# A change to a kernel

A Trainium2 kernel in raw Bass. Each change is traced through the code before it is run; then its result is given, and at the end why.

## The inputs

From the reference program:

~~~python
D_MODEL = 1024
BATCH = 1
SEQ = 128
DEPTH = 2
DEC_BATCH = 1
DEC_SEQ = 256
PAST_LEN = 128
GRID_W = 64
N_ATTN_LAYERS = (DEPTH + 1) // 2
N_FOURIER_LAYERS = DEPTH // 2
HEAD_DIM = 64
ATTN_WIDTH = D_MODEL // 2
N_HEADS = ATTN_WIDTH // HEAD_DIM
N_KV_HEADS = N_HEADS // 4
KV_GROUPS = N_HEADS // N_KV_HEADS
KV_WIDTH = N_KV_HEADS * HEAD_DIM
WINDOW = 128
Q_BLOCK = 128
POOL_WINDOWS = (2, 4, 8, 16)
POOL_GROUPS = len(POOL_WINDOWS)
POOL_WIDTH = D_MODEL // 2
POOL_GROUP_DIM = POOL_WIDTH // POOL_GROUPS
MIX_IN_A = ATTN_WIDTH + 2 * KV_WIDTH + POOL_WIDTH
MIX_OUT_A = ATTN_WIDTH + POOL_WIDTH
FOURIER_GROUPS = 4
FOURIER_WIDTH = D_MODEL
FOURIER_GROUP_DIM = FOURIER_WIDTH // FOURIER_GROUPS
N_EXPERT_GROUPS = 4
EXPERTS_PER_GROUP = 4
N_EXPERTS = N_EXPERT_GROUPS * EXPERTS_PER_GROUP
TOP_K = 2
D_EXPERT = D_MODEL // 2
ROPE_THETA = 10000.0
EPS = 1e-6
NEG = -1e30
kernel_name = "hybrid_dit_window_pool_fourier_hmoe_step"
~~~

The reference program's inputs, by name, type and shape:

~~~text
x_prompt: float32 [1, 128, 1024]
x_sample: float32 [1, 256, 1024]
cache_k: float32 [1, 1, 128, 2, 64]
cache_v: float32 [1, 1, 128, 2, 64]
c: float32 [1, 1024]
c_ctx: float32 [1024]
ada_w: float32 [2, 1024, 6144]
ada_b: float32 [2, 6144]
norm_mix: float32 [2, 1024]
norm_ffn: float32 [2, 1024]
a_w_in: float32 [1, 1024, 1280]
a_q_norm: float32 [1, 64]
a_k_norm: float32 [1, 64]
a_sink: float32 [1, 8]
pool_w: float32 [1, 4, 128, 128]
pool_scale: float32 [1, 512]
a_w_out: float32 [1, 1024, 1024]
f_w_in: float32 [1, 1024, 1024]
f_w_out: float32 [1, 1024, 1024]
router_g_w: float32 [2, 1024, 4]
router_g_b: float32 [2, 4]
router_e_w: float32 [2, 1024, 16]
router_e_b: float32 [2, 16]
moe_w1: float32 [2, 16, 1024, 512]
moe_w3: float32 [2, 16, 1024, 512]
moe_w2: float32 [2, 16, 512, 1024]
~~~

## The kernel

This version passes the check below. Parts that the changes do not touch are left out, as marked.

~~~python
from contextlib import ExitStack
import concourse.bass as bass
from concourse import mybir
import numpy as np
F32 = mybir.dt.float32
F32R = mybir.dt.float32r
BF16 = mybir.dt.bfloat16
I32 = mybir.dt.int32
ALU = mybir.AluOpType
ACT = mybir.ActivationFunctionType
AX = mybir.AxisListType
P = 128
D = 1024
KT = D // P
L = 2
SEQ = 128
DEC = 256
TOK = SEQ + DEC
NT = TOK // P
# ... lines 20 to 30 left out
NE = 16
NG = 4
# ... lines 33 to 36 left out
FD = D // FG
HALF = 512
BLK = 64
PAIRS = 2 * TOK
NPAIR = NE // 2
QUAD = 4 * BLK
HIGH_SPLIT = 768
NQUAD = NE // 4
END_PARTS = [(0, HALF), (HALF, HALF + HALF // 2), (HALF + HALF // 2, D)]
NOV = (PAIRS - NE) // BLK
NTHR = -(-TOK // BLK) - 1
# ... lines 48 to 52 left out
SLOT = KT * HALF
ADA_C = 6 * D // HALF
# ... lines 55 to 61 left out
def constant_columns():
# ... lines 63 to 72 left out
    rows = {
        "iota": np.arange(QUAD),
        "desc": np.tile(np.arange(EPG, 0, -1), NG),
        "limit": BLK * np.arange(1, NTHR + 1),
        "tri": (np.arange(NE)[None, :] < np.arange(NE)[:, None]).astype(float).ravel(),
        "jrow": np.arange(NOV),
        "first": BLK * np.arange(NE),
        "shift": BLK * NE - BLK - BLK * np.arange(NE),
# ... lines 81 to 84 left out
def attention_columns():
# ... lines 86 to 90 left out
    for n, pos in enumerate((tok // GRID_W, tok % GRID_W)):
# ... lines 92 to 158 left out
        before = None
# ... lines 160 to 182 left out
def plan():
# ... lines 184 to 203 left out
    def project(l):
        for hh in range(2):
            for i in range(NT):
                t.add(("out", l, hh, i), "dve")
                if (hh, i) == (1, 1):
# ... lines 209 to 366 left out
def build(nc, x_prompt, x_sample, cache_k, cache_v, ada_w,
# ... lines 368 to 397 left out
    with ctx:
# ... lines 399 to 413 left out
        x = sb("x", [P, NT, D])
        h = sb("h", [P, NT, D])
        T = sb("T", [P, KT, TOK])
        Z = sb("Z", [P, 7424])
        gate_b = sb("gate_b", [P, 2, D])
        special = sb("special", [P, max(N_ATT, N_FOUR)])
        cst = sb("cst", [P, N_CONST])
        before_bf, ones_bf = (sb(f"{k}_bf", [P, P], BF16)[:, :] for k in ("before", "ones"))
        Ms = sb("Ms", [P, NT + 1, NE], BF16)
        ada_row = sb("ada_row", [P, 2, HALF])
# ... lines 424 to 438 left out
        stat = sb("stat", [P, 2, NT])
        first_squares = sb("first_squares", [P, 2, NT])
# ... lines 441 to 453 left out
        zeros = Z[:, at - P - HALF:at]
# ... lines 455 to 488 left out
        aT = zone(FC * 2 * BLK).rearrange("p (k s) -> p k s", k=FC)
# ... lines 490 to 493 left out
        zone(D - HIGH_SPLIT)
        S1 = special[:, 0:NT * QUAD].rearrange("p (t s) -> p t s", t=NT)
        assert at <= 7424
        h_low = sb_over("h_low", [P, NT, D], F32R, "h")
        high_in = NT * QUAD
        assert high_in + 2 * D + HIGH_SPLIT <= N_ATT
        h_high = [sb_over(f"h_high{t}", [P, D], F32R, "special", high_in + t * D) for t in range(2)]
        h_high.append(sb_over("h_high2", [P, HIGH_SPLIT], F32R, "special", high_in + 2 * D))
        h_high.append(sb_over("h_high3", [P, D - HIGH_SPLIT], F32R, "Z", high_at))
# ... lines 503 to 507 left out
        def high_pieces(t, hh):
            cuts = [HALF * hh, HALF * (hh + 1)]
# ... lines 510 to 514 left out
        scratch = special[:, 0:D]
# ... lines 516 to 548 left out
        ys = sb_over("ys", [P, 2, D], F32R, "T")
        Cs = sb_over("Cs", [P, 2, TOK], F32R, "T", 2 * D)
        wg = sb_over("wg", [P, D], F32, "T", D)
        row_weight = sb("row_weight", [P, 2, 2])
        gate_row = sb_over("gate_row", [P, 2, HALF], F32R, "ada_row")
# ... lines 554 to 565 left out
        banks = [ctx.enter_context(nc.psum_tensor(f"bank{i}", [P, HALF], F32)) for i in range(8)]
# ... lines 567 to 614 left out
        steps = ("sel_ready",
# ... lines 616 to 627 left out
                 "gated_out",
                 "down_high",
                 "down_out",
                 "back_full",
                 "back_out")
        pairs = [{k: sem(f"{k}_{l}") for k in steps} for l in range(L)]
        overs = [{k: sem(f"over_{k}_{l}") for k in steps + ("weights", "done")} for l in range(L)]
# ... lines 635 to 639 left out
        def in_halves(n):
# ... lines 641 to 643 left out
            return NS <= 6 * p + m < 3 * 6 or p == NPAIR - 1
        def late_count(n):
            return 16 * sum(in_halves(i) for i in range(n % NS, n + 1, NS))
        def last_use(n, half=1):
            if expert_item(n):
                l, p, m = expert_item(n)
                if m < 4:
                    return pairs[l]["up_full" if half else "up_half"], 2 * p + m // 2 + 1
                return pairs[l]["down_full"], 2 * p + half + 1 + (p == NPAIR - 1 and half)
# ... lines 653 to 655 left out
            for c, m in enumerate(N_WIN):
# ... lines 657 to 676 left out
        def store_tokens(e, i, a, b, backs):
            e.wait_ge(pairs[L - 1]["back_out"], (NPAIR - 1) * 2 * NT + backs)
# ... lines 679 to 681 left out
        def _(sp):
# ... lines 683 to 718 left out
            for n, src in enumerate(before0):
# ... lines 720 to 724 left out
            for l in range(L):
                n0, s, o = n_exp[l], pairs[l], overs[l]
                if l == 1:
                    for n, src in enumerate(before1):
# ... lines 729 to 750 left out
                for j in range(3 * 6, 6 * (NPAIR - 1)):
# ... lines 752 to 754 left out
                with sp.If(blocks > 0):
                    with sp.Fori(0, NOV) as j:
                        with sp.If(j < blocks):
                            sp.wait_ge(s["down_full"], 2 * (NPAIR - 1))
                            sp.wait_ge(o["done"], j + 1)
                            ex = sp.value_load(plan_i[0:1, bass.ds(j, 1)], min_val=0, max_val=NE - 1)
                            for m, w in enumerate((moe_w1, moe_w3, moe_w2)):
                                sp.dma_start(ring[:, m, :], w[l, bass.ds(ex, 1), :, :].rearrange("a p n -> p (a n)"))\
                                  .then_inc(o["weights"], 16)
                sp.wait_ge(o["done"], blocks + 1)
                p = NPAIR - 1
# ... lines 766 to 774 left out
            for i in range(NT):
                store_tokens(sp, i, 0, HALF, i + 1)
            for i in (0, 2):
                store_tokens(sp, i, HALF, D, 2 * NT + i + 1)
# ... lines 779 to 789 left out
        def _(act):
# ... lines 791 to 793 left out
            def rms(s, t):
# ... lines 795 to 798 left out
                act.activation(h[:, t, :], x[:, t, :], ACT.Square, accum_out=stat[:, 0, t:t + 1])
                act.drain()
                act.activation(stat[:, 1, t:t + 1], stat[:, 0, t:t + 1], ACT.Sqrt, scale=1.0 / D, bias=con("eps"))\
                   .then_inc(rms_ready, 1)
            def ada_product(n):
# ... lines 804 to 812 left out
                emptied_inc(act.activation(ada_row[:, n % 2, :], b[:, :], ACT.Copy))
            def ada_read(n):
                l, cc = ADA[n]
                if cc in GATE_CHUNKS:
# ... lines 817 to 819 left out
                    for k in range(2):
                        b = stage_bank(("gate", n, k), act)
                        emptied_inc(act.activation(gate_b[:, k, HALF * (cc % 2):HALF * (cc % 2 + 1)], b[:, :], ACT.Copy))
# ... lines 823 to 837 left out
            def first_affine(j, t):
# ... lines 839 to 846 left out
                if j % 2:
                    stage_bank(key, act)
                    emptied_inc(act.drain())
# ... lines 850 to 859 left out
            def high_part(l, i):
                for hh in range(2):
                    key = ("tokens", l, i, hh)
                    act.wait_ge(full, turn[key][1])
                    for a, e in high_pieces(i, hh):
                        last = act.activation(high(i, a, e), banks[turn[key][0]][:, a - HALF * hh:e - HALF * hh], ACT.Copy)
                    last.then_inc(h_high_out, 1)
            def exps(i, half):
# ... lines 868 to 870 left out
                for n in range(4):
                    pr = heads(i, 4 * half + n, 4 * half + n + 1)[:, 0, 0:w]
                    act.activation(pr, pr, ACT.Exp, bias=nmx[:, n:n + 1], accum_out=den[:, n:n + 1])
                act.activation(es, es, ACT.Exp).then_inc(p_exp, 1)
            def turned(i, half):
                w = SEQ if i == 0 else TOK
                for n in range(4 * half, 4 * half + 4):
                    b = stage_bank(("PT", i, n), act)
                    if NH * i + n >= 4:
                        act.wait_ge(pv_done, (NH * i + n) // 2 - 1)
                    emptied_inc(act.activation(PT[:, n % 4, 0:w], b[:, 0:w], ACT.Copy))
            def z_copy(cc, i):
                if turn[("z", cc, i)][2] == "act":
                    b = stage_bank(("z", cc, i), act)
                    w, a = W_IN_COLS[cc], sum(W_IN_COLS[:cc])
                    emptied_inc(act.activation(z[:, i, a:a + w], b[:, 0:w], ACT.Copy))
            act.wait_ge(small_in, loads[small_in])
            act.activation(rows_silu[:, :], rows[:, :], ACT.Silu).then_inc(cond_rows, 1)
            rms(0, 0)
            ada_product(0)
            rms(0, 1)
            rms(0, 2)
            first_affine(0, 1)
            for j in range(1, 4):
                ada_product(j)
                first_affine(j, 1)
            for cc in range(2):
                for i in range(NT):
                    z_copy(cc, i)
            act.wait_ge(dve_emptied, turn[("z", 1, 2)][3])
            act.wait_ge(act_emptied, turn[("z", 1, 1)][3])
            act.activation(sq[:, :, :], z[:, :, 0:QKW], ACT.Square).then_inc(qk_squares, 1)
            act.wait_ge(qk_sums, 1)
            act.activation(rsq, ssq, ACT.Sqrt, scale=1.0 / HD, bias=con("eps")).then_inc(qk_rms_ready, 1)
            for i in range(NT):
                z_copy(2, i)
            ada_product(4)
            for g in range(NPG + 1):
                if g < NPG:
                    b = stage_bank(("pool", g), act)
                    if g >= 2:
                        act.wait_ge(full, turn[("pooled", g - 2)][1])
                    emptied_inc(act.activation(pooled[:, g % 2, :], b[:, 0:TOK], ACT.Copy))
                if g > 0:
                    b = stage_bank(("pooled", g - 1), act)
                    emptied_inc(act.activation(T[:, 4 + g - 1, :], b[:, 0:TOK], ACT.Identity,
                                               scale=colv[:, R_PS + g - 1:R_PS + g]))
            ada_product(5)
            ada_read(4)
            ada_product(6)
            ada_read(5)
            b = stage_bank("kT", act)
            emptied_inc(act.activation(kT, b[:, 0:TOK + PAST], ACT.Copy))
            for cc in range(NH // 2):
                b = stage_bank(("qT", cc), act)
                emptied_inc(act.activation(qT[:, cc, :], b[:, 0:TOK], ACT.Copy))
            exps(0, 0)
            ada_product(7)
            exps(0, 1)
            ada_product(8)
            ada_product(9)
            turned(0, 0)
            exps(1, 0)
            ada_product(10)
            turned(0, 1)
            exps(1, 1)
            ada(11, 13)
            turned(1, 0)
            exps(2, 0)
            ada_product(13)
            ada(14, 16)
            turned(1, 1)
            exps(2, 1)
            ada_product(16)
            turned(2, 0)
            ada_product(17)
            turned(2, 1)
            def moe(l):
                def silu(s, p):
                    act.wait_ge(s["up_full"], 2 * p + 1)
                    act.activation(sil, psA[:, :], ACT.Silu).then_inc(s["silu_out"], 1)
                def comb_copy(s, p, b, w):
                    act.wait_ge(s["comb_full"], p + 1)
                    for k, (a, e) in enumerate(((0, SEQ), (SEQ, TOK))):
                        act.activation(weighted_rows[0:w, a:e], psK[0][0:w, a:e], ACT.Copy, accum_out=row_weight[0:w, b, k:k + 1])
                    act.activation(Cs[0:w, b, :], psK[0][0:w, 0:TOK], ACT.Sign).then_inc(s["comb_out"], 1)
# ... lines 957 to 966 stand in the diff
                    hidden_cols(s, p)
                s, o = pairs[l], overs[l]
                for step in range(4):
                    act.wait_ge(s["gathered"], step + 1)
                    act.activation(xT[:, 0, 2 * step:2 * step + 2, :], psX[step % 2][:, :].rearrange("p (k s) -> p k s", k=2),
                                   ACT.Copy).then_inc(s["x_cols"], 1)
                for p in range(NPAIR - 1):
                    pair(s, p, p % 2)
                    down_high(s, p, 2 * BLK)
                act.wait_ge(plan_ready, l + 1)
                blocks = act.value_load(plan_i[0:1, NOV:NOV + 1], min_val=0, max_val=NOV)
                with act.If(blocks > 0):
                    with act.Fori(0, NOV) as j:
                        with act.If(j < blocks):
                            act.wait_ge(o["up_full"], 2 * j + 1)
                            act.activation(sil, psA[:, :], ACT.Silu).then_inc(o["silu_out"], 1)
                            comb_copy(o, j, 0, BLK)
# ... lines 984 to 1002 stand in the diff
                    affine(2, 0)
                    affine(2, 1)
                    ada_product(21)
                    affine(2, 2)
                    ada_read(20)
                    ada_read(21)
                    for g in range(FG):
                        b = stage_bank(("uT", 2 * g + 1), act)
                        emptied_inc(act.activation(uT[:, 2 * g + 1, :], b[:, 0:TOK], ACT.Copy))
                    for g in range(FG):
                        for i in range(NT):
                            if turn[("v", i, g)][2] == "act":
                                b = stage_bank(("v", i, g), act)
                                emptied_inc(act.activation(v[:, i, g, :], b[:, 0:VW], ACT.Copy))
                    middle = banks[turn["fM"][0]]
                    def middle_out(g):
                        act.wait_ge(dve_emptied, turn[("fT", 2 * g)][3])
                        for half, row, _ in times(middle[32 * g:32 * g + 1, :], T[0:1, 2 * g + 1, :]):
                            last = act.activation(row, half, ACT.Copy)
                        last.then_inc(middle_out_done, 1)
                    for g in range(FG):
                        b = stage_bank(("fT", 2 * g + 1), act)
                        emptied_inc(act.activation(uT[:, 2 * g + 1, 0:CTX_T + LAT_T], b[:, 0:CTX_T + LAT_T], ACT.Copy))
                        if g > 0:
                            middle_out(g - 1)
                    stage_bank("fM", act)
                    middle_out(FG - 1)
                    emptied_inc(act.drain())
                norm_ffn_act(l)
                high_part(l, 1)
                act.wait_ge(params_in, loads[params_in])
                b = stage_bank(("logits", l), act)
                emptied_inc(act.activation(lrow, b[:, 0:TOK], ACT.Identity, bias=router_b[:, l:l + 1]))
                high_part(l, 2)
                n = LAST_GATE[l]
                act.wait_ge(g_shifted, 2 * l + 2)
                act.activation(eg, dg, ACT.Exp)
                act.activation(ee, de, ACT.Exp).then_inc(g_exp, 1)
                ada_product(n + 1)
                ada_read(n)
                ada_read(n + 1)
                if l == 0:
                    ada_product(20)
                moe(l)
                if l == 0:
                    act.wait_ge(sums_ready, 1)
                    act.dma_start(special[:, 0:N_FOUR], four_const).then_inc(special_in, 16)
            store_tokens(act, 1, HALF, D, 2 * NT + 2)
        @block.vector
        def _(dve):
            def settle():
                dve.drain()
            def emptied_inc(ins):
                ins.then_inc(dve_emptied, 1)
            def bc(ap, *shape):
                return ap.to_broadcast([P, *shape])
            def norm(s, t):
                dve.wait_ge(rms_ready, NT * s + t + 1)
                dve.reciprocal(stat[:, 0, t:t + 1], stat[:, 1, t:t + 1])
                settle()
                dve.tensor_scalar(h[:, t, :], x[:, t, :], stat[:, 0, t:t + 1], None, ALU.mult).then_inc(normed, 1)
            def affine(s, t):
                l, f = s // 2, s % 2
                b = stage_bank(("norm", s, t, 1), dve)
                c = min(t, 1)
                for k in range(4):
                    last = dve.tensor_scalar(T[:, 4 + k, t * P:(t + 1) * P], b[:, k * P:(k + 1) * P],
                                             mcol[:, l, f, 4 + k, 1, c:c + 1], mcol[:, l, f, 4 + k, 0, c:c + 1],
                                             ALU.mult, ALU.add)
                emptied_inc(last)
            def first_affine(j, t):
                key = ("norm", 0, t, j // 2)
                dve.wait_ge(full, turn[key][1])
                c = min(t, 1)
                for k in (2 * j, 2 * j + 1):
                    last = dve.tensor_scalar(T[:, k, t * P:(t + 1) * P], banks[turn[key][0]][:, k % 4 * P:(k % 4 + 1) * P],
                                             mcol[:, 0, 0, k, 1, c:c + 1], mcol[:, 0, 0, k, 0, c:c + 1], ALU.mult, ALU.add)
                last.then_inc(first_cols["dve"], 1)
                if j % 2:
                    stage_bank(key, dve)
                    emptied_inc(dve.drain())
# ... lines 1084 to 1108 left out
            def low_part(l, i):
                for hh in range(2):
                    dve.wait_ge(h_high_out, 2 * NT * l + 2 * i + hh + 1)
                    b = stage_bank(("tokens", l, i, hh), dve)
                    for a, e in high_pieces(i, hh):
                        last = dve.tensor_tensor(h_low[:, i, a:e], b[:, a - HALF * hh:e - HALF * hh], high(i, a, e), ALU.subtract)
                    emptied_inc(last)
            def gated_add(l):
                dve.wait_ge(act_emptied, turn[("gate", MIX_GATE[l] + 1, 1)][3])
                for hh in range(2):
                    for i in range(NT):
                        b = stage_bank(("out", l, hh, i), dve)
                        cs = slice(HALF * hh, HALF * (hh + 1))
                        n = NT * hh + i
                        gated = scratch[:, HALF * (n % 2):HALF * (n % 2 + 1)]
# ... lines 1124 to 1126 left out
                        if hh == 1:
# ... lines 1128 to 1161 left out
            def route(l):
                low_part(l, 1)
                b = stage_bank(("router", l), dve)
                parts = b[:, 0:TOK].rearrange("p (t q n) -> p t n q", t=NT, q=4)[:, :, 0:NG + NE, :]
                emptied_inc(dve.tensor_reduce(lg, parts, AX.X, ALU.add))
# ... lines 1167 to 1208 left out
                dve.tensor_scalar(ge, rank, float(BLK), float(BLK * NE), ALU.is_ge, ALU.mult)
# ... lines 1210 to 1216 left out
                one_hot(pairs[l], QUAD)
# ... lines 1218 to 1236 left out
                dve.scalar_tensor_tensor(off, ovb, float(BLK), con("shift"), ALU.mult, ALU.add)
# ... lines 1238 to 1240 left out
                dve.tensor_scalar(off, off, -float(BLK * NE), 1.0 / (BLK * NE), ALU.add, ALU.mult)
# ... lines 1242 to 1255 left out
                weighted(pairs[l], QUAD)
            def moe(l):
# ... lines 1258 to 1266 left out
                def weights_and_gates(s, p, b, w):
                    dve.wait_ge(s["comb_out"], p + 1)
                    dve.tensor_scalar(wg[0:w, :], gate_b[0:w, 0, :], row_weight[0:w, b, 0:1], None, ALU.mult)
                    settle()
                    dve.scalar_tensor_tensor(wg[0:w, :], gate_b[0:w, 1, :], row_weight[0:w, b, 1:2], wg[0:w, :],
                                             ALU.mult, ALU.add)
                    settle()
                def gated_part(s, p, w, n, a, e):
                    dve.wait_ge(s["down_full"], 2 * p + n + 1)
                    dve.tensor_tensor(wg[0:w, a:e], end_banks[n][0:w, 0:e - a], wg[0:w, a:e], ALU.mult)\
                       .then_inc(s["gated_out"], 1)
                def low_part_of(s, p, w, n, a, e):
                    dve.wait_ge(s["down_high"], 2 * p + n + 1)
                    dve.tensor_tensor(ys[0:w, 1, a:e], wg[0:w, a:e], ys[0:w, 0, a:e], ALU.subtract).then_inc(s["down_out"], 1)
                def down_parts(s, p, w):
                    for hh in range(2):
                        gated_part(s, p, w, hh, HALF * hh, HALF * (hh + 1))
                    settle()
                    for hh in range(2):
                        low_part_of(s, p, w, hh, HALF * hh, HALF * (hh + 1))
                def add_back(s, p, out):
                    for n in range(2 * NT):
                        dve.wait_ge(s["back_full"], p * (2 * NT) + (n + 1))
                        a = x[:, n // 2, HALF * (n % 2):HALF * (n % 2 + 1)]
                        dve.tensor_tensor(a, a, out[n][:, :], ALU.add).then_inc(s["back_out"], 1)
                    settle()
                def last_back(n, i):
                    a, e = END_PARTS[n]
                    j = NT * n + i
                    dve.wait_ge(s["back_full"], (NPAIR - 1) * 2 * NT + j + 1)
                    dve.tensor_tensor(x[:, i, a:e], x[:, i, a:e], psB_end[j][:, 0:e - a], ALU.add)\
                       .then_inc(s["back_out"], 1)
                def end_part(op, n):
                    op(s, NPAIR - 1, 2 * BLK, n, *END_PARTS[n])
                def pair(s, p, b):
                    q, half = p // 2, p % 2
                    if 0 < p < NPAIR - 1:
                        down_parts(s, p - 1, 2 * BLK)
# ... lines 1305 to 1314 left out
                    weights_and_gates(s, p, b, 2 * BLK)
# ... lines 1316 to 1318 left out
                s, o = pairs[l], overs[l]
                dve.sem_inc(o["done"], 1)
                dve.wait_ge(s["gathered"], 4)
                dve.wait_ge(act_emptied, turn[("gate", LAST_GATE[l] + 1, 1)][3])
                for p in range(NPAIR - 1):
                    pair(s, p, p % 2)
                down_parts(s, NPAIR - 2, 2 * BLK)
                dve.wait_ge(plan_ready, l + 1)
                blocks = dve.value_load(plan_i[0:1, NOV:NOV + 1], min_val=0, max_val=NOV)
                with dve.If(blocks > 0):
                    add_back(o, 0, 3 * psK)
                    with dve.Fori(0, NOV) as j:
                        with dve.If(j < blocks):
                            one_hot(o, BLK)
                            settle()
                            weighted(o, BLK)
                            dve.wait_ge(o["gathered"], j + 1)
                            dve.tensor_copy(xT[:, 0, :, 0:BLK], psX[0][:, :].rearrange("p (k s) -> p k s", k=KT))\
# ... lines 1337 to 1340 left out
                            weights_and_gates(o, j, 0, BLK)
                            down_parts(o, j, BLK)
                            add_back(o, j + 1, 3 * psK)
                            dve.drain().then_inc(o["done"], 1)
                    dve.memset(Cs[:, 0, :].bitcast(F32), 0.0)
                dve.drain().then_inc(sums_ready, 1)
                pair(s, NPAIR - 1, 1)
# ... lines 1348 to 1372 left out
            for k, r in enumerate((R_CCTX, R_C)):
# ... lines 1374 to 1395 left out
            dve.tensor_copy(before_bf, con("before"))
# ... lines 1397 to 1522 left out
            for g in range(FG):
                b = stage_bank(("fT", 2 * g), dve)
                dve.wait_ge(act_emptied, turn[("fT", 2 * g + 1)][3])
                for f, ops in enumerate(((ALU.subtract, ALU.add), (ALU.add, ALU.subtract))):
# ... lines 1527 to 1534 left out
        def _(pe):
# ... lines 1536 to 1543 left out
            def item(n, w=HALF):
# ... lines 1545 to 1600 left out
            def project(l, n0):
                for hh in range(2):
                    w = item(n0 + hh)
                    for i in range(NT):
                        b = begin(("out", l, hh, i))
                        if l == 0 and hh == 0:
                            done_by(("oT", i), ("pooled", NPG - 1))
                        for k in range(KT):
                            if l == 1 and (hh, i) == (0, 0):
# ... lines 1610 to 1615 left out
                        if (hh, i) == (1, 1):
# ... lines 1617 to 1621 left out
            def tokens(l, t):
                normed_cols(2 * l + 1, t)
                for hh in range(2):
                    tokens_half(l, t, hh)
            def tokens_half(l, t, hh):
                b = begin(("tokens", l, t, hh))
                for q in range(4):
                    last = pe.transpose(b[:, q * P:(q + 1) * P], T[:, 4 * hh + q, t * P:(t + 1) * P], ident)
# ... lines 1630 to 1674 left out
            def moe(l):
                s, o = pairs[l], overs[l]
# ... lines 1677 to 1721 left out
                def up_part(out, b, s0, ws, k0, k1):
                    for k in range(k0, k1):
                        for u, w in enumerate(ws):
                            last = pe.matmul(out[BLK * u:BLK * (u + 1), :], xT[:, b, k, s0 + BLK * u:s0 + BLK * (u + 1)],
# ... lines 1726 to 1735 left out
                def down_columns(w2, k, a, e):
                    if (a, e) == (HALF, D):
                        return w2[:, FC * a:FC * e].rearrange("p (c k n) -> p c k n", c=2, k=FC)[:, :, k, :]
                    return w2[:, FC * a:FC * e].rearrange("p (k n) -> p k n", k=FC)[:, k, :]
                def down(k, n, ws, a, e):
                    for u, w2 in enumerate(ws):
                        out = end_banks[n][BLK * u:BLK * (u + 1), 0:e - a]
                        if (a, e) == (HALF, D):
                            out = out.rearrange("p (c n) -> p c n", c=2)
                        last = pe.matmul(out, aT[:, k, BLK * u:BLK * (u + 1)],
                                         down_columns(w2, k, a, e), start=(k == 0), stop=(k == FC - 1), skip_group_check=True)
                    return last
                def back_columns(s, t, a, e, b, w, bank):
                    for part in range(2):
                        last = pe.matmul(bank[:, 0:e - a], Cs[0:w, b, t * P:(t + 1) * P], ys[0:w, part, a:e],
                                         start=(part == 0), stop=(part == 1))
                    last.then_inc(s["back_full"], 1)
                def back(s, n, b, w, bank):
                    hh = n % 2
                    back_columns(s, n // 2, HALF * hh, HALF * (hh + 1), b, w, bank)
                def pair(p):
                    q, half, b = p // 2, p % 2, p % 2
                    first, last, late = p == 0, p == NPAIR - 1, p >= NPAIR - 2
# ... lines 1759 to 1800 left out
                    def backs(n0, n1):
                        for n in range(n0, n1):
# ... lines 1803 to 1811 left out
                            if n == 5:
                                pe.wait_ge(s["back_out"], added + 1)
                            back(s, n, 1 - b, 2 * BLK, psB[n])
# ... lines 1815 to 1818 left out
                    s0 = 2 * BLK * half
# ... lines 1820 to 1825 left out
                    if p >= 2:
                        pe.wait_ge(s["back_out"], added)
                    combine_rows(s, s0, 2 * BLK)
# ... lines 1829 to 1843 left out
                    else:
                        backs(2, 2 * NT)
                        pe.wait_ge(s["gated_out"], 2 * p)
                    pe.wait_ge(s["act_cols"], p + 1)
                    ws = slots(4)
                    def last_backs(n):
                        pe.wait_ge(s["down_out"], 2 * p + n + 1)
                        for t in range(NT):
                            j = NT * n + t
                            if j > 6:
                                pe.wait_ge(s["back_out"], (NPAIR - 1) * 2 * NT + j - 6)
                            back_columns(s, t, *END_PARTS[n], 1, 2 * BLK, psB_end[j])
                    arrive(4, 0)
                    for k in range(FC):
                        done = down(k, 0, ws, 0, HALF)
                    done.then_inc(s["down_full"], 1)
                    arrive(4, 1)
                    if not last:
                        for k in range(FC):
                            done = down(k, 1, ws, HALF, D)
                        done.then_inc(s["down_full"], 1)
                        return
                    pe.wait_ge(s["comb_out"], NPAIR)
                    for k in range(FC):
                        done = down(k, 1, ws, *END_PARTS[1])
                    done.then_inc(s["down_full"], 1)
                    pe.wait_ge(s["back_out"], (NPAIR - 1) * 2 * NT)
                    for k in range(FC):
# ... lines 1872 to 1875 left out
                        done = down(k, 2, ws, *END_PARTS[2])
                    done.then_inc(s["down_full"], 1)
# ... lines 1878 to 1882 left out
                for p in range(NPAIR - 1):
# ... lines 1884 to 1886 left out
                with pe.If(blocks > 0):
                    pe.wait_ge(s["comb_out"], NPAIR - 1)
                    pe.wait_ge(s["down_out"], 2 * (NPAIR - 1))
                    pe.wait_ge(s["back_out"], (NPAIR - 2) * 2 * NT)
                    pe.wait_ge(s["act_cols"], NPAIR - 1)
                    for n in range(2 * NT):
                        if n >= 2:
                            pe.wait_ge(o["back_out"], n - 1)
                        back(o, n, 0, 2 * BLK, psK[n % 2])
                    with pe.Fori(0, NOV) as j:
                        with pe.If(j < blocks):
                            pe.wait_ge(o["sel_ready"], j * NT + NT)
                            gather(psX[0], 0, KT, BLK).then_inc(o["gathered"], 1)
# ... lines 1900 to 1907 left out
                            combine_rows(o, 0, BLK)
                            pe.wait_ge(o["act_cols"], j + 1)
                            for hh in range(2):
                                for k in range(FC):
                                    done = down(k, hh, [ring[:, 2, :]], HALF * hh, HALF * (hh + 1))
                                done.then_inc(o["down_full"], 1)
                            pe.wait_ge(o["comb_out"], j + 1)
                            pe.wait_ge(o["down_out"], 2 * j + 2)
                            for n in range(2 * NT):
                                pe.wait_ge(o["back_out"], j * (2 * NT) + (2 * NT + n - 1))
                                back(o, n, 0, BLK, psK[n % 2])
                pair(NPAIR - 1)
            pe.wait_ge(zeros_ready, 1)
            for _ in range(2):
                pe.matmul(banks[7][:, :], zeros[:, 0:P], zeros[:, P:P + HALF], start=True, stop=True)
# ... lines 1923 to 1928 left out
            for _ in range(4):
                pe.matmul(banks[7][:, 0:HALF // 2], zeros[:, 0:P], zeros[:, P:P + HALF // 2], start=True, stop=True)
# ... lines 1931 to 1952 left out
            def keep_warm(n, w=HALF):
# ... lines 1954 to 1956 left out
            keep_warm(1, HALF // 2)
# ... lines 1958 to 2033 left out
            def values(i, half, between=None):
# ... lines 2035 to 2042 left out
                def products(n):
                    done_by(("PT", i, n + 1))
                    for k, kt in enumerate(keys):
# ... lines 2046 to 2059 left out
                if half:
                    pe.drain().then_inc(full, 1)
# ... lines 2062 to 2144 left out
def kernel(**inputs):
# ... lines 2146 to 2151 left out
    heads = arrays["a_w_out"][:, 0:AW].reshape(1, NKV, NH // NKV, HD, D).transpose(0, 2, 1, 3, 4)
    arrays["a_w_out"] = np.concatenate([heads.reshape(1, AW, D), arrays["a_w_out"][:, AW:]], 1)
# ... lines 2154 to 2163 left out
    w = arrays["ada_w"].reshape(L, D, 2, 3, KT, P)
    turned = np.stack([w[:, :, :, 0], w[:, :, :, 1]], -2).reshape(L, D, 2, 2 * D)
    arrays["ada_w"] = np.concatenate([turned, w[:, :, :, 2].reshape(L, D, 2, D)], -1).reshape(L, D, 6 * D)
    arrays["ada_w"] = np.stack(by_partition(arrays["ada_w"], [HALF] * ADA_C), 1)
    arrays["a_w_in"] = np.concatenate(by_partition(arrays["a_w_in"][0], W_IN_COLS), 1)
    for name in ("a_w_out", "f_w_in", "f_w_out"):
        arrays[name] = np.stack(by_partition(arrays[name][0], [HALF, HALF]))
    for name, widths in (("moe_w1", [DE]), ("moe_w3", [DE]), ("moe_w2", [e - a for a, e in END_PARTS])):
# ... lines 2172 to 2179 left out
    outs = {"y_prompt": (1, SEQ, D), "y_sample": (1, DEC, D),
# ... lines 2181 to 2186 left out
~~~

## The check

Each version is built for the chip and then run in the instruction-level simulator with its race detector on. The run must end, and the outputs must be finite and agree with the reference within bounds. A version can fail by a data race, a semaphore race, a deadlock, NaN or inf, wrong values, a read of memory that it has not written, or a refusal by the build. The simulator fills memory that was never written with NaN and refuses most reads of bytes that still belong to an earlier tile. The race detector takes semaphore waits and drains, with what follows from them, as order. Queue order serves between TensorE's matmuls and transposes, except in the row-tile case below; on another engine it does not order a compute instruction's write after an earlier compute instruction's read, whatever the distance. It also counts as data races, when nothing orders them, two engines on one PSUM bank and 32-partition quadrant, reads included; two matmuls from different row tiles of one tiling mode into one bank and quadrant; and two Pool instructions in which different Q7 cores both read or both write the same 16 partitions, the cores being counted from each operand's start partition. A wait on an engine's compute instruction covers its earlier compute instructions. Most reads of SBUF or PSUM bytes last written under another tensor's name are refused, padding included.

## Change 1, to the kernel above

~~~diff
--- before.py
+++ after.py
@@ -957,10 +957,15 @@
                 def hidden_cols(s, p):
                     act.wait_ge(s["mid_full"], p + 1)
                     act.activation(aT, psA[:, :].rearrange("p (k s) -> p k s", k=FC), ACT.Copy).then_inc(s["act_cols"], 1)
-                def down_high(s, p, w, parts=((0, HALF), (HALF, D))):
-                    for n, (a, e) in enumerate(parts):
-                        act.wait_ge(s["gated_out"], 2 * p + n + 1)
-                        act.activation(ys[0:w, 0, a:e], wg[0:w, a:e], ACT.Copy).then_inc(s["down_high"], 1)
+                def high_part_of(s, p, w, n, a, e):
+                    act.wait_ge(s["gated_out"], 2 * p + n + 1)
+                    act.activation(ys[0:w, 0, a:e], wg[0:w, a:e], ACT.Copy).then_inc(s["down_high"], 1)
+                def down_high(s, p, w):
+                    for hh in range(2):
+                        high_part_of(s, p, w, hh, HALF * hh, HALF * (hh + 1))
+                def squares_of_first_half(i):
+                    act.wait_ge(s["back_out"], (NPAIR - 1) * 2 * NT + i + 1)
+                    act.activation(h[:, i, 0:HALF], x[:, i, 0:HALF], ACT.Square, accum_out=first_squares[:, 0, i:i + 1])
                 def pair(s, p, b):
                     silu(s, p)
                     comb_copy(s, p, b, 2 * BLK)
@@ -984,19 +989,20 @@
                             hidden_cols(o, j)
                             down_high(o, j, BLK)
                 pair(s, NPAIR - 1, 1)
-                down_high(s, NPAIR - 1, 2 * BLK, END_PARTS)
+                for n, (a, e) in enumerate(END_PARTS):
+                    if l == 0 and n == len(END_PARTS) - 1:
+                        squares_of_first_half(0)
+                        squares_of_first_half(1)
+                    high_part_of(s, NPAIR - 1, 2 * BLK, n, a, e)
+                if l == 0:
+                    squares_of_first_half(2)
             for l in range(L):
                 if l == 1:
                     act.activation(stat[:, 1, 0:1], con("eps"), ACT.Sqrt)
-                    done = END_PARTS[-1][0]
-                    for i in range(NT):
-                        act.wait_ge(pairs[0]["back_out"], (NPAIR - 1) * 2 * NT + NT + i + 1)
-                        act.activation(h[:, i, 0:done], x[:, i, 0:done], ACT.Square, accum_out=first_squares[:, 0, i:i + 1])
-                    act.drain()
                     act.activation(first_squares[:, 1, :], first_squares[:, 0, :], ACT.Identity, scale=1.0 / D, bias=con("eps"))
                     for i in range(NT):
                         act.wait_ge(x_ready, NT + i + 1)
-                        act.activation(h[:, i, done:], x[:, i, done:], ACT.Square, accum_out=stat[:, 0, i:i + 1])
+                        act.activation(h[:, i, HALF:], x[:, i, HALF:], ACT.Square, accum_out=stat[:, 0, i:i + 1])
                         act.drain()
                         act.activation(stat[:, 1, i:i + 1], stat[:, 0, i:i + 1], ACT.Sqrt, scale=1.0 / D,
                                        bias=first_squares[:, 1, i:i + 1]).then_inc(rms_ready, 1)
~~~

### Trace

**Step 1. The hunks in order.**
- Hunk 1a: `down_high(s, p, w, parts)` splits into `high_part_of(s, p, w, n, a, e)`, which waits on `gated_out`, copies `wg` to `ys[0:w, 0, a:e]` and increments `down_high`, and a `down_high` that calls it for two halves.
- Hunk 1b: the new `squares_of_first_half(i)` waits on `back_out`, reads `x[:, i, 0:512]`, writes `h[:, i, 0:512]` and accumulates into `first_squares[:, 0, i]`. It increments no semaphore.
- Hunk 2a: the end of `moe(l)` on ScalarE now loops over `END_PARTS`. For l = 0 it puts squares 0 and 1 before part 2 and square 2 after it.
- Hunk 2b: in the l = 1 prologue the three Squares over columns 0:768 go, with their `back_out` waits at `NT + i + 1` and the `act.drain()` after them.
- Hunk 2c: the later Square covers `HALF:` (512 columns) instead of `done:` (256 columns).

**Step 2. Does the split of `down_high` change any count?** For pair p the old default parts were (0,512) and (512,1024). The new loop gives hh = 0: 0 to 512, and hh = 1: 512 to 1024, with waits at 2p+1 and 2p+2. For p = 0 these are 1 and 2; for p = 3, 7 and 8; for p = 6, 13 and 14. For the last pair p = 7, n = 0, 1, 2 wait for 15, 16, 17 with parts (0,512), (512,768), (768,1024). The overflow call `down_high(o, j, BLK)` waits for 2j+1 and 2j+2. DVE's `low_part_of` waits for `down_high` at 2p+n+1, the same numbers. Nothing moves here.

**Step 3. Are the `back_out` values of the new Squares right?** `add_back` adds 2·NT = 6 per pair, and pairs 0 to 6 give (NPAIR-1)·6 = 42. The last pair's `last_back(n, i)` adds to `x[:, i, a:e]` and waits for `back_full` at 42 + NT·n + i + 1. Its increments for n = 0 bring `back_out` to 43, 44 and 45 for i = 0, 1, 2. The new wait is 42 + i + 1, that is 43, 44, 45. Part 0 is columns 0:512, exactly what the Square reads. `store_tokens(sp, i, 0, HALF, i + 1)` uses the same count for the same columns. The x read is therefore ordered after its write.

**Step 4. Do the two Squares still cover all of x?** The first covers 0:512 and the second 512:1024; together that is D = 1024, and the scale 1/D is applied to each partial sum once. Columns 512:768 formerly had a wait of their own at `back_out` 42+3+i+1. Now only `act.wait_ge(x_ready, NT + i + 1)` stands before them. The increment of `x_ready` is in lines left out. The old code used it for columns 768:1024, the part n = 2; whether every DVE add of part 1 precedes it rests on those lines, and it is left open.

**Step 5. Could the new waits in the middle of the parts lock up?** ScalarE's queue is in order, so part 2's copy now waits for `back_out` ≥ 44. That needs DVE's `last_back(0, 0)` and `last_back(0, 1)`, which need PE's `last_backs(0)`, which needs `down_out` 15, which needs `down_high` 15. ScalarE issues that increment at n = 0, before the Squares. So there is no cycle through part 0 itself. A cycle would need DVE to run `low_part_of` for n = 2 before `last_back(0, ...)`, or PE to place `last_backs(0)` after something that needs part 2's result. Both call orders (DVE lines 1348 to 1372, PE lines 1872 to 1875 and 1878 to 1882) are left out. This stays unsettled.

**Step 6. Is `h` free when the Squares write it earlier?** `h_low` lies over `h` and is read by PE's gathers. In layer 0 PE's gathers precede the last pair's up products and its `last_backs`, and `back_out` 43 follows from those through PE's `back_full`. The wait on `back_out` thus covers PE's earlier reads. A write through the name `h` is not a read under another name, and nothing printed reads `h[:, i, 0:512]` before the next `norm` rewrites it. The early write holds up.

**Step 7. What orders the accumulator writes before the Identity?** The reader is `act.activation(first_squares[:, 1, :], first_squares[:, 0, :], ACT.Identity, ...)`, which reads all three columns of row 0. Formerly `act.drain()` stood between the Squares and it. The new ScalarE stream from the Squares on is:
1. Squares 0 and 1, with no increment.
2. `high_part_of` n = 2: wait for `gated_out` 17, copy, increment `down_high`.
3. Square 2: wait for `back_out` 45, no increment.
4. `act.wait_ge(sums_ready, 1)`, then `act.dma_start(special[:, 0:N_FOUR], four_const)`.
5. `act.activation(stat[:, 1, 0:1], con("eps"), ACT.Sqrt)`.
6. The Identity.

No drain is left in it. The question is whether some wait brings back word of Square 2.

**Step 8. Test each wait.** `sums_ready` is incremented by `dve.drain().then_inc(sums_ready, 1)` before DVE's `pair(s, NPAIR - 1, 1)`, hence before the last pair's add-backs; it cannot follow from Square 2. `back_out` 45 is met before Square 2 starts. The copy of part 2 increments `down_high` to 17 after Squares 0 and 1, and a wait on what follows from it would cover them. But ScalarE's only later data-dependent wait before the Identity is `back_out` 45, which is part 0's count and does not need part 2's copy. The next one, `x_ready`, comes after the Identity. So none of the three columns is ordered, and column 2 has no chance of being so.

**Step 9. Does queue order or the Sqrt between serve?** The Trainium skill's VectorE page, in its warning that the pipeline flush does not make a same-engine read-after-write safe, reports a ScalarE accumulator output read stale by the next op without a semaphore. It says one intervening op removed the staleness in measurements on VectorE. The detector, however, takes only semaphore waits and drains as order, apart from TensorE's queue. The Sqrt is neither, and the `dma_start` is not a completion wait. The write of `first_squares[:, 0, 2:3]` and the Identity's read of the same bytes are unordered on every schedule.

**Step 10. The remaining places.** The Square at `HALF:` into `stat[:, 0, i]` keeps its own `act.drain()` before the Sqrt. That drain also covers the Identity's write of row 1, read as the bias. Operands are all legal SBUF ones for ScalarE, and `first_squares` existed with this shape.

**Step 11. Weighing.** The lost drain between the accumulators and the Identity is certain from printed lines, on ScalarE at the start of layer 1. The call orders of step 5 could hang, but only through unseen lines, and step 4's point is likewise only possible. The forecast is a data race on `first_squares[:, 0, :]`, a read after a write on one engine with nothing to order it.

Verdict before the run: it fails with a data race (chance of passing: 5 in 100).

### Result

The version failed with a data race.

~~~text
RaceCondition: Single-core race (core 0)
READ(first_squares_77) without proper synchronization with prior op WRITE(first_squares_77) which is Activation instruction #208, but this READ is only synchronized with Activation instructions through #207.
Prior Instruction I-1045 : ACT Activation wait:S[back_out_0]>=43 out=[dt.float32@h_51_set:[[3072, 128], [1, 512]], dt.float32@first_squares_77_set:[[6, 128], [1, 1]]] in=[dt.float32@x_50_set:[[3072, 128], [1, 512]], 0, 1, 0] func=ActivationFunctionType.Square 
Current Instruction I-1055 : ACT Activation out=[dt.float32@first_squares_77_set+3:[[6, 128], [1, 3]]] in=[dt.float32@first_squares_77_set:[[6, 128], [1, 3]], dt.float32@cst_56_set+128:[[1226, 128], [1, 1]], 0.0009765625, 0] func=ActivationFunctionType.Identity 
~~~

## Trying a fix

Step 7 found this fault. Activation #208, I-1045 with `back_out_0` at 43, is Square 0 writing `first_squares`; I-1055 is the Identity, synchronized only through #207. A drain directly before the Identity covers all three Squares and delays no copy of the last pair.

~~~diff
--- before.py
+++ after.py
@@ -1000,4 +1000,5 @@
                 if l == 1:
                     act.activation(stat[:, 1, 0:1], con("eps"), ACT.Sqrt)
+                    act.drain()
                     act.activation(first_squares[:, 1, :], first_squares[:, 0, :], ACT.Identity, scale=1.0 / D, bias=con("eps"))
                     for i in range(NT):
~~~

The drain stands after Square 2 and before the read of row 0, so all three accumulator columns are ordered. It waits only for earlier ScalarE instructions, so it adds no count and no cycle between engines. What remains is a second fault: columns 512:768 now rest on `x_ready`, whose increment is left out. It likely follows the DVE adds of part 1, so a pass is likely. Chance of passing: 92 in 100.

The patched version passed the check.

The pass confirms that a drain before the Identity is enough in the simulator; the patched version was not run on a chip. The patch cures the fault and keeps the early Squares and the 512-column split. Through the drain the Identity also waits for the Sqrt in front of it, whose result it does not read. The forecast's "likely follows the DVE adds of part 1" guesses at left-out lines; the pass agrees but does not show those lines. What the try calls "a second fault" was only an open question: the patched version keeps those columns on `x_ready` and passes.

## Why change 1 failed

The rule comes from the check: on ScalarE only semaphore waits and drains, with what follows from them, give order. Before the change, the `act.drain()` after the loop of Squares protected the Identity's read; it was deleted together with that loop. A drain gives real completion order, since the Trainium skill's PSUM page says that it waits for the engine to go fully idle.

On a chip the outcome is unclear. The VectorE page measured a ScalarE accumulator read stale by the next op, but here a Sqrt lies between, and its remedy of one intervening op is stated for VectorE (not run here).

The trace in hindsight. The forecast was right, by the real cause. Steps 7 and 8 decided it and hold. The message confirms column 0 of `first_squares`; columns 1 and 2 follow from the code, since Squares 1 and 2 come later in the queue.

Step 8's claim that 45 "does not need part 2" leaned on DVE and PE call orders that are left out; the message's bound at #207 agrees with it. Step 4's doubt over `x_ready` and step 5's possible lock-up are settled for the simulator by the patched version, which keeps both and adds only a drain. Step 6 on `h` also rested partly on unseen lines, and the same pass bears it out.

To carry over. When work on an engine other than TensorE is moved, or code around it is deleted, check that a drain, or a wait that follows from those instructions, still stands between the last write and its reader on the same engine; an `accum_out` is such a write.
